# A change to a kernel

A Trainium2 kernel in Tile. Each change is traced through the code before it is run; then its result is given, and at the end why.

## The inputs

From the reference program:

~~~python
D_MODEL = 2048
BATCH = 1
SEQ = 512
DEPTH = 1
CHUNK = 64
N_PREV = 8
N_BAND = N_PREV + 1
MEM_LEN = 256
HEAD_DIM = 128
W_A = 512
CONV_WIDTH = 3
H_B = 8
W_B = H_B * HEAD_DIM
H_M = 4
W_M = H_M * HEAD_DIM
N_BRANCH = 3
MAX_REL = 256
EPS = 1e-6
SPLIT_SIZES = (W_A, W_A, W_A, W_A,
               W_B, W_B, W_B, W_B,
               W_M, W_M,
               D_MODEL, D_MODEL, D_MODEL)
N_IN = sum(SPLIT_SIZES)
kernel_name = "hybrid_gated_conv_chunkattn_memory"
_drawn_inputs = setup_inputs
def setup_inputs(seed: int = 0) -> dict:
    key = jax.random.key(seed)
    ks = jax.random.split(key, 20)
    f32 = jnp.float32
    nrm = lambda k, shape, scale: jax.random.normal(k, shape, f32) * scale
    return {
        "x": nrm(ks[0], (BATCH, SEQ, D_MODEL), 1.0),
        "mem": nrm(ks[1], (BATCH, MEM_LEN, D_MODEL), 1.0),
        "norm_g": 1.0 + nrm(ks[2], (DEPTH, D_MODEL), 0.02),
        "w_in": nrm(ks[3], (DEPTH, D_MODEL, N_IN), D_MODEL ** -0.5),
        "b_gate": nrm(ks[4], (DEPTH, N_BRANCH, D_MODEL), 0.02),
        "conv_w": nrm(ks[5], (DEPTH, CONV_WIDTH, W_A), CONV_WIDTH ** -0.5),
        "q_norm_g": 1.0 + nrm(ks[6], (DEPTH, HEAD_DIM), 0.02),
        "k_norm_g": 1.0 + nrm(ks[7], (DEPTH, HEAD_DIM), 0.02),
        "rel_table": nrm(ks[8], (DEPTH, 2 * MAX_REL + 1, H_B), 0.5),
        "mem_norm_g": 1.0 + nrm(ks[9], (DEPTH, D_MODEL), 0.02),
        "w_mem_kv": nrm(ks[10], (DEPTH, D_MODEL, 2 * W_M), D_MODEL ** -0.5),
        "mq_norm_g": 1.0 + nrm(ks[11], (DEPTH, HEAD_DIM), 0.02),
        "mk_norm_g": 1.0 + nrm(ks[12], (DEPTH, HEAD_DIM), 0.02),
        "w_branch_a": nrm(ks[13], (DEPTH, W_A, D_MODEL), W_A ** -0.5),
        "w_branch_b": nrm(ks[14], (DEPTH, W_B, D_MODEL), W_B ** -0.5),
        "w_branch_m": nrm(ks[15], (DEPTH, W_M, D_MODEL), W_M ** -0.5),
        "w_out": nrm(ks[16], (DEPTH, D_MODEL, D_MODEL), (2.0 * DEPTH * D_MODEL) ** -0.5),
    }
def setup_inputs(seed=0):
    import zlib
    import numpy as np
    out = dict(_drawn_inputs(seed))
    spreads = {}
    factors = {'norm_g': 5.846,
     'b_gate': 8.0,
     'q_norm_g': 64.0,
     'k_norm_g': 64.0,
     'rel_table': 35.968,
     'mem_norm_g': 64.0,
     'mq_norm_g': 64.0,
     'mk_norm_g': 64.0}
    for name, (base, spread) in spreads.items():
        noise = np.random.default_rng([zlib.crc32(name.encode()), seed]).standard_normal(out[name].shape)
        drawn = base * np.exp(spread * noise) if base else spread * noise
        out[name] = __import__('jax').numpy.asarray(drawn.astype(out[name].dtype))
    for name, factor in factors.items():
        out[name] = (out[name] * factor).astype(out[name].dtype)
    return out
~~~

## The kernel

This version passes the check below.

~~~python
from contextlib import ExitStack
import numpy as np
import concourse.bass as bass
import concourse.tile as tile
from concourse import mybir
from concourse.masks import make_identity
from concourse._compat import with_exitstack
F32 = mybir.dt.float32
F32R = mybir.dt.float32r
BF16 = mybir.dt.bfloat16
AF = mybir.ActivationFunctionType
ALU = mybir.AluOpType
AX = mybir.AxisListType
PSUM = bass.MemoryType.PSUM
P = 128
D = 2048
S = 512
MEM = 256
NK = D // P
NT = S // P
NMT = MEM // P
DH = 128
HB = 8
HM = 4
KB = 2
EPS = 1e-6
NEG = -1.0e30
ZLEN = 639
A_B, A_C, A_X, A_Z = 0, 512, 1024, 1536
C_Q, C_K, C_V, C_BZ = 2048, 3072, 4096, 5120
C_MQ, C_MZ = 6144, 6656
G_A, G_B, G_M = 7168, 9216, 11264
@with_exitstack
def trunk_layer(ctx: ExitStack, tc, x, mem, gx, gm, w_in, w_kv, bg, cw, hg, relz, w_a, w_b, w_m, w_o, out):
    nc = tc.nc
    cst = ctx.enter_context(tc.tile_pool(name="cst", bufs=1))
    big = ctx.enter_context(tc.tile_pool(name="big", bufs=1))
    wst = ctx.enter_context(tc.tile_pool(name="wst", bufs=2))
    tmp = ctx.enter_context(tc.tile_pool(name="tmp", bufs=2))
    sml = ctx.enter_context(tc.tile_pool(name="sml", bufs=4))
    ps_mm = ctx.enter_context(tc.tile_pool(name="ps_mm", bufs=4, space=PSUM))
    ps_at = ctx.enter_context(tc.tile_pool(name="ps_at", bufs=1, space=PSUM))
    dram = ctx.enter_context(tc.tile_pool(name="dram", bufs=2, space=bass.MemoryType.DRAM))
    ident = cst.tile([P, P], F32, name="ident")
    make_identity(nc, ident)
    mhalf = cst.tile([P, 8], F32, name="mhalf")
    nc.vector.memset(mhalf, -0.5)
    gm_sb = cst.tile([P, NK], F32, name="gm_sb")
    gx_sb = cst.tile([P, NK], F32, name="gx_sb")
    bg_sb = cst.tile([P, 3, NK], F32, name="bg_sb")
    cw_sb = cst.tile([P, 3, 4], F32, name="cw_sb")
    hg_sb = cst.tile([P, 4], F32, name="hg_sb")
    def unit_tile(i, name, dtype=F32):
        return big.tile([P, 4, S], dtype, tag=f"u{i}", name=name)
    def rstd_of(ss, n, scale, name):
        v = sml.tile([P, n], F32, tag="rv", name=f"v_{name}")
        nc.vector.tensor_scalar(v, ss, scale, EPS, ALU.mult, ALU.add)
        r = sml.tile([P, n], F32, tag="rr", name=f"r_{name}")
        nc.gpsimd.tensor_tensor(r, v, mhalf[:, :n], op=ALU.pow)
        t = sml.tile([P, n], F32, tag="rt", name=f"t_{name}")
        nc.vector.tensor_mul(t, r, r)
        nc.vector.tensor_mul(t, t, v)
        nc.vector.tensor_scalar(t, t, -0.5, 1.5, ALU.mult, ALU.add)
        nc.vector.tensor_mul(r, r, t)
        return r
    def norm_tile(src, t, u, g_sb, put, name):
        xt = big.tile([P, D], F32, tag=f"u{u}", name=f"{name}{t}")
        nc.sync.dma_start(xt, src[t * P:(t + 1) * P, :])
        ss2 = sml.tile([P, 2], F32, tag="ss2", name=f"ss2_{name}{t}")
        for j in range(2):
            junk = tmp.tile([P, 1024], BF16, tag="hs", name=f"junk_{name}{t}_{j}", bufs=3)
            nc.scalar.activation(junk, xt[:, j * 1024:(j + 1) * 1024], AF.Square, accum_out=ss2[:, j:j + 1])
        ss = sml.tile([P, 1], F32, tag="ss", name=f"ss_{name}{t}")
        nc.vector.tensor_add(ss, ss2[:, 0:1], ss2[:, 1:2])
        r = rstd_of(ss, 1, 1.0 / D, f"{name}{t}")
        nc.vector.tensor_scalar_mul(xt, xt, r)
        for k4 in range(NK // 4):
            pt = ps_at.tile([P, S], F32, tag="Q", name=f"pt_{name}{t}_{k4}")
            for j in range(4):
                k = 4 * k4 + j
                nc.tensor.transpose(pt[:, j * P:(j + 1) * P], xt[:, k * P:(k + 1) * P], ident)
            hs = tmp.tile([P, 4, P], F32, tag="hs", name=f"hs_{name}{t}_{k4}", bufs=3)
            nc.vector.tensor_tensor(
                hs, pt.rearrange("p (j c) -> p j c", j=4),
                g_sb[:, 4 * k4:4 * k4 + 4].unsqueeze(2).broadcast_to([P, 4, P]), op=ALU.mult)
            hi, lo = put(k4, t)
            nc.scalar.copy(hi, hs)
            nc.gpsimd.tensor_tensor(lo, hs, hi.bitcast(F32), op=ALU.subtract)
    def load_w(slab, k0, name):
        raw = wst.tile([P, KB, 512], F32, tag="raw", name=f"raw_{name}_{k0}", bufs=3)
        nc.sync.dma_start(raw, slab[k0 * P:(k0 + KB) * P, :].rearrange("(k p) n -> p k n", p=P))
        hi = wst.tile([P, KB, 512], F32R, tag="whi", name=f"whi_{name}_{k0}")
        nc.scalar.copy(hi, raw)
        lo = wst.tile([P, KB, 512], F32R, tag="wlo", name=f"wlo_{name}_{k0}")
        nc.vector.tensor_tensor(lo, raw, hi.bitcast(F32), op=ALU.subtract)
        return hi, lo
    last_mm = [None]
    def unit(name, slab, nk, act, evac, chan=True, nc_out=4):
        pss = [None] * nc_out
        for k0 in range(0, nk, KB):
            whi, wlo = load_w(slab, k0, name)
            for c in range(nc_out):
                if k0 == 0:
                    pss[c] = ps_mm.tile([P, S], F32, tag="mm", name=f"ps_{name}_{c}")
                cs = slice(c * P, (c + 1) * P)
                for kk in range(KB):
                    k = k0 + kk
                    ahi, alo = act(k)
                    if chan:
                        ops = ((whi[:, kk, cs], ahi), (whi[:, kk, cs], alo), (wlo[:, kk, cs], ahi))
                    else:
                        ops = ((ahi[:, cs], whi[:, kk, :]), (ahi[:, cs], wlo[:, kk, :]), (alo[:, cs], whi[:, kk, :]))
                    for i, (l, r) in enumerate(ops):
                        ins = nc.tensor.matmul(pss[c], l, r, start=(k == 0 and i == 0), stop=(k == nk - 1 and i == 2))
                        if last_mm[0] is not None and k == 0 and i == 0 and c == 0:
                            tc.add_manual_dep(
                                ins.ins, last_mm[0],
                                mybir.DependencyInfo(mybir.DependencyClass.NoSync, mybir.DependencyReason.DATA),
                                reason="units in order")
                if k0 + KB == nk:
                    evac(c, pss[c])
            last_mm[0] = ins.ins.name
    def qk_evac(name, gcol, dst):
        def evac(c, ps):
            raw = tmp.tile([P, 4, DH], F32, tag="hs", name=f"raw_{name}{c}", bufs=3)
            nc.scalar.copy(raw, ps.rearrange("p (h d) -> p h d", h=4))
            sq = tmp.tile([P, 4, DH], F32, tag="sq", name=f"sq_{name}{c}", bufs=1)
            nc.gpsimd.tensor_tensor(sq, raw, raw, op=ALU.mult)
            ss = sml.tile([P, 4], F32, tag="ss4", name=f"ss_{name}{c}")
            nc.vector.tensor_reduce(ss, sq, axis=AX.X, op=ALU.add)
            r = rstd_of(ss, 4, 1.0 / DH, f"{name}{c}")
            nc.vector.tensor_tensor(raw, raw, r.unsqueeze(2).broadcast_to([P, 4, DH]), op=ALU.mult)
            pt = ps_at.tile([P, 4, P], F32, tag="Q", name=f"pq_{name}{c}")
            for h in range(4):
                nc.tensor.transpose(pt[:, h, :], raw[:, h, :], ident)
            nc.scalar.mul(dst[:, :, c * P:(c + 1) * P], pt, gcol)
        return evac
    def split_to(hi, lo, f):
        nc.scalar.copy(hi, f)
        nc.gpsimd.tensor_tensor(lo, f, hi.bitcast(F32), op=ALU.subtract)
    def silu_evac(name, dst):
        def evac(c, ps):
            sg = tmp.tile([P, S], F32, tag="sig", name=f"sl_{name}{c}", bufs=4)
            nc.scalar.activation(sg, ps, AF.Sigmoid)
            nc.vector.tensor_mul(dst[:, c, :], ps, sg)
        return evac
    def attend(name, qT, kT, v_of, nkeys, bias, gate, yhi, ylo):
        po = ps_at.tile([P, S], F32, tag="O", name=f"po_{name}")
        for t in range(NT):
            n = nkeys(t)
            psc = ps_at.tile([P, S], F32, tag="S", name=f"psc_{name}_{t}")
            nc.tensor.matmul(psc[:, :n], qT[:, t * P:(t + 1) * P], kT[:, :n], start=True, stop=True)
            p = tmp.tile([P, S], F32, tag="p", name=f"p_{name}_{t}")
            nm = sml.tile([P, 1], F32, tag="nm", name=f"nm_{name}_{t}")
            rs = sml.tile([P, 1], F32, tag="rs", name=f"rs_{name}_{t}")
            if bias is not None:
                nc.vector.tensor_tensor_reduce(p[:, :n], psc[:, :n], bias[:, S - n:], -1.0, 3.0e38, ALU.add, ALU.min, nm)
                nc.scalar.activation(p[:, :n], p[:, :n], AF.Exp, bias=nm, scale=-1.0, accum_out=rs)
            else:
                nc.vector.tensor_reduce(nm, psc[:, :n], axis=AX.X, op=ALU.max, negate=True)
                nc.scalar.activation(p[:, :n], psc[:, :n], AF.Exp, bias=nm, accum_out=rs)
            ri = sml.tile([P, 1], F32, tag="ri", name=f"ri_{name}_{t}")
            nc.vector.reciprocal(ri, rs)
            nc.vector.tensor_scalar_mul(p[:, :n], p[:, :n], ri)
            ptp = ps_at.tile([P, S], F32, tag="T", name=f"ptp_{name}_{t}")
            for kt in range(n // P):
                nc.tensor.transpose(ptp[:, kt * P:(kt + 1) * P], p[:, kt * P:(kt + 1) * P], ident)
            pT = tmp.tile([P, S], F32, tag="pT", name=f"pT_{name}_{t}")
            nc.scalar.copy(pT[:, :n], ptp[:, :n])
            for kt in range(n // P):
                nc.tensor.matmul(po[:, t * P:(t + 1) * P], v_of(kt), pT[:, kt * P:(kt + 1) * P],
                                 start=(kt == 0), stop=(kt == n // P - 1))
        yf = tmp.tile([P, S], F32, tag="yf", name=f"yf_{name}")
        nc.vector.tensor_mul(yf, po, gate)
        split_to(yhi, ylo, yf)
    nc.sync.dma_start(gm_sb, gm)
    mT = [unit_tile(i, f"memT{i}", F32R).rearrange("p a (b m) -> p (a b) m", m=MEM) for i in range(4)]
    def memT(k):
        return mT[k // 8][:, k % 8, :], mT[2 + k // 8][:, k % 8, :]
    def put_mem(k4, t):
        i, j = k4 // 2, (k4 % 2) * 4
        ts = slice(t * P, (t + 1) * P)
        return mT[i][:, j:j + 4, ts], mT[2 + i][:, j:j + 4, ts]
    for t in range(NMT):
        norm_tile(mem, t, 9 + t, gm_sb, put_mem, "mem")
    nc.sync.dma_start(gx_sb, gx)
    nc.sync.dma_start(hg_sb, hg)
    nc.sync.dma_start(bg_sb, bg)
    nc.sync.dma_start(cw_sb, cw)
    qg = cst.tile([P, 4], F32, name="qg")
    nc.vector.tensor_scalar_mul(qg, hg_sb, float(DH) ** -0.5)
    mkv = unit_tile(4, "mkv")
    mkT = mkv[:, 0:2, :].rearrange("p a (b m) -> p (a b) m", m=MEM)
    mv = mkv[:, 2:4, :]
    unit("mk", w_kv[:, 0:512], NK, memT, qk_evac("mk", hg_sb[:, 3:4], mkT), chan=False, nc_out=NMT)
    h_hi = big.tile([P, NK, S], F32R, tag="hh", name="h_hi")
    h_lo = big.tile([P, NK, S], F32R, tag="hl", name="h_lo")
    def put_h(k4, t):
        ts = slice(t * P, (t + 1) * P)
        return h_hi[:, 4 * k4:4 * k4 + 4, ts], h_lo[:, 4 * k4:4 * k4 + 4, ts]
    def hT(k):
        return h_hi[:, k, :], h_lo[:, k, :]
    for t in range(NT):
        norm_tile(x, t, 9 + t % 2, gx_sb, put_h, "x")
    unit("mv", w_kv[:, 512:1024], NK, memT, lambda c, ps: nc.scalar.copy(mv[:, c, :], ps), chan=False, nc_out=NMT)
    def slab(c0):
        return w_in[:, c0:c0 + 512]
    mq = unit_tile(5, "mq")
    smz = unit_tile(6, "smz")
    unit("mq", slab(C_MQ), NK, hT, qk_evac("mq", qg[:, 2:3], mq), chan=False)
    unit("mz", slab(C_MZ), NK, hT, silu_evac("mz", smz))
    ym_hi, ym_lo = unit_tile(7, "ym_hi", F32R), unit_tile(8, "ym_lo", F32R)
    for h in range(HM):
        attend(f"m{h}", mq[:, h, :], mkT[:, h, :], lambda kt, h=h: mv[:, kt, h * DH:(h + 1) * DH],
               lambda t: MEM, None, smz[:, h, :], ym_hi[:, h, :], ym_lo[:, h, :])
    yb = []
    for g in range(2):
        uq, uk, uv, uz, uh, ul = ((0, 1, 2, 3, 9, 10), (4, 5, 6, 0, 1, 2))[g]
        q_sb, k_sb, v_sb, sbz = (unit_tile(u, f"{n}{g}") for u, n in ((uq, "q"), (uk, "k"), (uv, "v"), (uz, "sbz")))
        unit(f"q{g}", slab(C_Q + 512 * g), NK, hT, qk_evac(f"q{g}", qg[:, 0:1], q_sb), chan=False)
        unit(f"k{g}", slab(C_K + 512 * g), NK, hT, qk_evac(f"k{g}", hg_sb[:, 1:2], k_sb), chan=False)
        unit(f"bz{g}", slab(C_BZ + 512 * g), NK, hT, silu_evac(f"bz{g}", sbz))
        unit(f"v{g}", slab(C_V + 512 * g), NK, hT, lambda c, ps, v=v_sb: nc.scalar.copy(v[:, c, :], ps), chan=False)
        yh, yl = unit_tile(uh, f"yb_hi{g}", F32R), unit_tile(ul, f"yb_lo{g}", F32R)
        yb.append((yh, yl))
        for j in range(4):
            h = 4 * g + j
            bias = tmp.tile([P, S], F32, tag="bias", name=f"bias{h}")
            skew = dram.tile([P, ZLEN], F32, tag="skew", name=f"skew{h}")
            nc.sync.dma_start(skew, relz[h:h + 1, :].broadcast_to([P, ZLEN]))
            nc.sync.dma_start(bias, bass.AP(tensor=skew.tensor, offset=skew.offset + 127, ap=[[ZLEN - 1, P], [1, S]]))
            nc.vector.memset(bias[0:64, S - 64:], NEG)
            attend(f"b{h}", q_sb[:, j, :], k_sb[:, j, :], lambda kt, j=j, v=v_sb: v[:, kt, j * DH:(j + 1) * DH],
                   lambda t: (t + 1) * P, bias, sbz[:, j, :], yh[:, j, :], yl[:, j, :])
    mg = [None] * 4
    def gate_and_branch(br, gi, gc, wbr, nk, act, first, fin):
        sigs = [None] * 4
        def gate_evac(c, ps):
            sigs[c] = tmp.tile([P, S], F32, tag="sig", name=f"sg_{br}_{gi}_{c}", bufs=4)
            j = 4 * gi + c
            bi = "abm".index(br)
            nc.scalar.activation(sigs[c], ps, AF.Sigmoid, bias=bg_sb[:, bi, j:j + 1])
        def branch_evac(c, ps):
            if first:
                nc.vector.tensor_mul(mg[gi][:, c, :], ps, sigs[c])
                return
            nc.vector.tensor_mul(sigs[c], ps, sigs[c])
            nc.gpsimd.tensor_tensor(mg[gi][:, c, :], mg[gi][:, c, :], sigs[c], op=ALU.add)
            if fin is not None:
                split_to(fin[0][:, c, :], fin[1][:, c, :], mg[gi][:, c, :])
        unit(f"g{br}{gi}", slab(gc + 512 * gi), NK, hT, gate_evac)
        unit(f"w{br}{gi}", wbr[:, 512 * gi:512 * (gi + 1)], nk, act, branch_evac)
    def act_b(k):
        return yb[k // 4][0][:, k % 4, :], yb[k // 4][1][:, k % 4, :]
    for gi in range(4):
        mg[gi] = unit_tile((3, 4, 5, 6)[gi], f"mg{gi}")
        gate_and_branch("b", gi, G_B, w_b, HB, act_b, True, None)
    saz = unit_tile(0, "saz")
    unit("az", slab(A_Z), NK, hT, silu_evac("az", saz))
    u_sb = unit_tile(1, "u_sb")
    unit("ac", slab(A_C), NK, hT, lambda c, ps: nc.scalar.copy(u_sb[:, c, :], ps))
    def conv_evac(c, ps):
        u = u_sb[:, c, :]
        nc.vector.tensor_mul(u, ps, u)
        y = tmp.tile([P, S], F32, tag="yf", name=f"cv{c}")
        nc.vector.tensor_scalar_mul(y, u, cw_sb[:, 2, c:c + 1])
        nc.vector.scalar_tensor_tensor(y[:, 1:], u[:, :S - 1], cw_sb[:, 1, c:c + 1], y[:, 1:], ALU.mult, ALU.add)
        nc.vector.scalar_tensor_tensor(y[:, 2:], u[:, :S - 2], cw_sb[:, 0, c:c + 1], y[:, 2:], ALU.mult, ALU.add)
        nc.gpsimd.tensor_tensor(saz[:, c, :], saz[:, c, :], y, op=ALU.mult)
    unit("ax", slab(A_X), NK, hT, conv_evac)
    ya_hi, ya_lo = unit_tile(9, "ya_hi", F32R), unit_tile(10, "ya_lo", F32R)
    def ab_evac(c, ps):
        y = tmp.tile([P, S], F32, tag="yf", name=f"ya{c}")
        nc.vector.tensor_mul(y, ps, saz[:, c, :])
        split_to(ya_hi[:, c, :], ya_lo[:, c, :], y)
    unit("ab", slab(A_B), NK, hT, ab_evac)
    for gi in range(4):
        gate_and_branch("a", gi, G_A, w_a, 4, lambda k: (ya_hi[:, k, :], ya_lo[:, k, :]), False, None)
    mh = []
    for gi in range(4):
        a, b = ((0, 1), (2, 9), (10, 3), (4, 5))[gi]
        mh.append((unit_tile(a, f"mh{gi}", F32R), unit_tile(b, f"ml{gi}", F32R)))
        gate_and_branch("m", gi, G_M, w_m, HM, lambda k: (ym_hi[:, k, :], ym_lo[:, k, :]), False, mh[gi])
    def act_o(k):
        return mh[k // 4][0][:, k % 4, :], mh[k // 4][1][:, k % 4, :]
    for n in range(4):
        ns = slice(512 * n, 512 * (n + 1))
        def o_evac(c, ps, ns=ns, n=n):
            xr = tmp.tile([P, S], F32, tag="hs", name=f"xr{n}_{c}", bufs=3)
            nc.sync.dma_start(xr, x[c * P:(c + 1) * P, ns])
            nc.vector.tensor_add(xr, xr, ps)
            nc.sync.dma_start(out[c * P:(c + 1) * P, ns], xr)
        unit(f"o{n}", w_o[:, ns], NK, act_o, o_evac, chan=False)
_cache = {}
def kernel(x, mem, norm_g, w_in, b_gate, conv_w, q_norm_g, k_norm_g, rel_table,
           mem_norm_g, w_mem_kv, mq_norm_g, mk_norm_g, w_branch_a, w_branch_b, w_branch_m, w_out):
    import concourse.bacc as bacc
    from concourse.bass_utils import run_bass_kernel_spmd as run
    def cols(v, n):
        return np.ascontiguousarray(np.asarray(v).reshape(n, P).T)
    rev = np.asarray(rel_table)[0, ::-1, :].T
    relz = np.concatenate([np.repeat(rev[:, :1], 255, axis=1), rev[:, :384]], axis=1)
    ins = {
        "x": np.asarray(x)[0],
        "mem": np.asarray(mem)[0],
        "gx": cols(norm_g, NK),
        "gm": cols(mem_norm_g, NK),
        "w_in": np.asarray(w_in)[0],
        "w_kv": np.asarray(w_mem_kv)[0],
        "bg": np.asarray(b_gate)[0].reshape(3, NK, P).transpose(2, 0, 1),
        "cw": np.asarray(conv_w)[0].reshape(3, 4, P).transpose(2, 0, 1),
        "hg": np.stack([np.asarray(g)[0] for g in (q_norm_g, k_norm_g, mq_norm_g, mk_norm_g)], axis=1),
        "relz": relz,
        "w_a": np.asarray(w_branch_a)[0],
        "w_b": np.asarray(w_branch_b)[0],
        "w_m": np.asarray(w_branch_m)[0],
        "w_o": np.asarray(w_out)[0],
    }
    nc = bacc.Bacc("TRN2", target_bir_lowering=False, num_devices=1, dynamic_dma_scratch_size=2048)
    arrays, args = {}, []
    for name, a in ins.items():
        a = np.ascontiguousarray(a)
        arrays[f"in_{name}"] = a
        args.append(nc.dram_tensor(f"in_{name}", a.shape, mybir.dt.from_np(a.dtype), kind="ExternalInput").ap())
    args.append(nc.dram_tensor("out_y", (S, D), F32, kind="ExternalOutput").ap())
    with tile.TileContext(nc) as tc:
        trunk_layer(tc, *args)
    r = run(nc, [arrays], core_ids=[0])
    return r.results[0]["out_y"].reshape(1, S, D)
~~~

## The check

Each version is built for the chip and then run in the instruction-level simulator with its race detector on. The run must end, and the outputs must be finite and agree with the reference within bounds. A version can fail by a data race, a semaphore race, a deadlock, NaN or inf, wrong values, a read of memory that it has not written, or a refusal by the build. The simulator fills memory that was never written with NaN and refuses most reads of bytes that still belong to an earlier tile. Tile gives a tile its slot at its first write; tiles of one tag take their slots in the order in which the code first writes them, while other ready work may be reordered; a deadlock over slots is found when the kernel is built.

## Change 1, to the kernel above

~~~diff
--- before.py
+++ after.py
@@ -63,66 +63,82 @@
         nc.vector.tensor_scalar(t, t, -0.5, 1.5, ALU.mult, ALU.add)
         nc.vector.tensor_mul(r, r, t)
         return r
-    def norm_tile(src, t, u, g_sb, put, name):
-        xt = big.tile([P, D], F32, tag=f"u{u}", name=f"{name}{t}")
-        nc.sync.dma_start(xt, src[t * P:(t + 1) * P, :])
-        ss2 = sml.tile([P, 2], F32, tag="ss2", name=f"ss2_{name}{t}")
-        for j in range(2):
-            junk = tmp.tile([P, 1024], BF16, tag="hs", name=f"junk_{name}{t}_{j}", bufs=3)
-            nc.scalar.activation(junk, xt[:, j * 1024:(j + 1) * 1024], AF.Square, accum_out=ss2[:, j:j + 1])
+    def norm_load(src, t, u, name):
+        xt = big.tile([P, 4, S], F32, tag=f"u{u}", name=f"{name}{t}")
+        for j in range(4):
+            nc.sync.dma_start(xt[:, j, :], src[t * P:(t + 1) * P, j * S:(j + 1) * S])
+        return xt
+    def norm_tile(xt, t, g_sb, put, name):
+        ss4 = sml.tile([P, 4], F32, tag="ss4", name=f"ss4_{name}{t}")
+        for j in range(4):
+            junk = tmp.tile([P, S], BF16, tag="sq", name=f"junk_{name}{t}_{j}", bufs=1)
+            nc.scalar.activation(junk, xt[:, j, :], AF.Square, accum_out=ss4[:, j:j + 1])
         ss = sml.tile([P, 1], F32, tag="ss", name=f"ss_{name}{t}")
-        nc.vector.tensor_add(ss, ss2[:, 0:1], ss2[:, 1:2])
+        nc.vector.tensor_reduce(ss, ss4, axis=AX.X, op=ALU.add)
         r = rstd_of(ss, 1, 1.0 / D, f"{name}{t}")
-        nc.vector.tensor_scalar_mul(xt, xt, r)
-        for k4 in range(NK // 4):
+        for k4 in range(4):
+            nc.vector.tensor_scalar_mul(xt[:, k4, :], xt[:, k4, :], r)
             pt = ps_at.tile([P, S], F32, tag="Q", name=f"pt_{name}{t}_{k4}")
             for j in range(4):
-                k = 4 * k4 + j
-                nc.tensor.transpose(pt[:, j * P:(j + 1) * P], xt[:, k * P:(k + 1) * P], ident)
-            hs = tmp.tile([P, 4, P], F32, tag="hs", name=f"hs_{name}{t}_{k4}", bufs=3)
+                nc.tensor.transpose(pt[:, j * P:(j + 1) * P], xt[:, k4, j * P:(j + 1) * P], ident)
+            hs = tmp.tile([P, 4, P], F32, tag="hs", name=f"hs_{name}{t}_{k4}", bufs=4)
             nc.vector.tensor_tensor(
                 hs, pt.rearrange("p (j c) -> p j c", j=4),
                 g_sb[:, 4 * k4:4 * k4 + 4].unsqueeze(2).broadcast_to([P, 4, P]), op=ALU.mult)
             hi, lo = put(k4, t)
             nc.scalar.copy(hi, hs)
             nc.gpsimd.tensor_tensor(lo, hs, hi.bitcast(F32), op=ALU.subtract)
-    def load_w(slab, k0, name):
+    def load_w(slab, k0, name, dst=None):
         raw = wst.tile([P, KB, 512], F32, tag="raw", name=f"raw_{name}_{k0}", bufs=3)
         nc.sync.dma_start(raw, slab[k0 * P:(k0 + KB) * P, :].rearrange("(k p) n -> p k n", p=P))
-        hi = wst.tile([P, KB, 512], F32R, tag="whi", name=f"whi_{name}_{k0}")
+        if dst is None:
+            hi = wst.tile([P, KB, 512], F32R, tag="whi", name=f"whi_{name}_{k0}")
+            lo = wst.tile([P, KB, 512], F32R, tag="wlo", name=f"wlo_{name}_{k0}")
+        else:
+            hi, lo = dst[:, 0:KB, :], dst[:, KB:2 * KB, :]
         nc.scalar.copy(hi, raw)
-        lo = wst.tile([P, KB, 512], F32R, tag="wlo", name=f"wlo_{name}_{k0}")
         nc.vector.tensor_tensor(lo, raw, hi.bitcast(F32), op=ALU.subtract)
         return hi, lo
-    last_mm = [None]
+    later = []
+    def tick():
+        for e in later:
+            e[0] -= 1
+        while later and later[0][0] <= 0:
+            later.pop(0)[1]()
+    def flush():
+        while later:
+            later.pop(0)[1]()
+    prev = [None]
+    order = mybir.DependencyInfo(mybir.DependencyClass.NoSync, mybir.DependencyReason.DATA)
+    def products(ps, c, k0, nk, w, act, chan):
+        whi, wlo = w
+        cs = slice(c * P, (c + 1) * P)
+        for kk in range(KB):
+            k = k0 + kk
+            ahi, alo = act(k)
+            if chan:
+                ops = ((whi[:, kk, cs], ahi), (whi[:, kk, cs], alo), (wlo[:, kk, cs], ahi))
+            else:
+                ops = ((ahi[:, cs], whi[:, kk, :]), (ahi[:, cs], wlo[:, kk, :]), (alo[:, cs], whi[:, kk, :]))
+            for i, (l, r) in enumerate(ops):
+                ins = nc.tensor.matmul(ps, l, r, start=(k == 0 and i == 0), stop=(k == nk - 1 and i == 2))
+                if i == 0 and kk == 0 and prev[0] is not None:
+                    tc.add_manual_dep(ins.ins, prev[0], order, reason="products in order")
+        prev[0] = ins.ins.name
+        tick()
     def unit(name, slab, nk, act, evac, chan=True, nc_out=4):
         pss = [None] * nc_out
         for k0 in range(0, nk, KB):
-            whi, wlo = load_w(slab, k0, name)
+            w = load_w(slab, k0, name)
             for c in range(nc_out):
                 if k0 == 0:
                     pss[c] = ps_mm.tile([P, S], F32, tag="mm", name=f"ps_{name}_{c}")
-                cs = slice(c * P, (c + 1) * P)
-                for kk in range(KB):
-                    k = k0 + kk
-                    ahi, alo = act(k)
-                    if chan:
-                        ops = ((whi[:, kk, cs], ahi), (whi[:, kk, cs], alo), (wlo[:, kk, cs], ahi))
-                    else:
-                        ops = ((ahi[:, cs], whi[:, kk, :]), (ahi[:, cs], wlo[:, kk, :]), (alo[:, cs], whi[:, kk, :]))
-                    for i, (l, r) in enumerate(ops):
-                        ins = nc.tensor.matmul(pss[c], l, r, start=(k == 0 and i == 0), stop=(k == nk - 1 and i == 2))
-                        if last_mm[0] is not None and k == 0 and i == 0 and c == 0:
-                            tc.add_manual_dep(
-                                ins.ins, last_mm[0],
-                                mybir.DependencyInfo(mybir.DependencyClass.NoSync, mybir.DependencyReason.DATA),
-                                reason="units in order")
+                products(pss[c], c, k0, nk, w, act, chan)
                 if k0 + KB == nk:
                     evac(c, pss[c])
-            last_mm[0] = ins.ins.name
     def qk_evac(name, gcol, dst):
         def evac(c, ps):
-            raw = tmp.tile([P, 4, DH], F32, tag="hs", name=f"raw_{name}{c}", bufs=3)
+            raw = tmp.tile([P, 4, DH], F32, tag="hs", name=f"raw_{name}{c}", bufs=4)
             nc.scalar.copy(raw, ps.rearrange("p (h d) -> p h d", h=4))
             sq = tmp.tile([P, 4, DH], F32, tag="sq", name=f"sq_{name}{c}", bufs=1)
             nc.gpsimd.tensor_tensor(sq, raw, raw, op=ALU.mult)
@@ -130,10 +146,12 @@
             nc.vector.tensor_reduce(ss, sq, axis=AX.X, op=ALU.add)
             r = rstd_of(ss, 4, 1.0 / DH, f"{name}{c}")
             nc.vector.tensor_tensor(raw, raw, r.unsqueeze(2).broadcast_to([P, 4, DH]), op=ALU.mult)
-            pt = ps_at.tile([P, 4, P], F32, tag="Q", name=f"pq_{name}{c}")
-            for h in range(4):
-                nc.tensor.transpose(pt[:, h, :], raw[:, h, :], ident)
-            nc.scalar.mul(dst[:, :, c * P:(c + 1) * P], pt, gcol)
+            def turn():
+                pt = ps_at.tile([P, 4, P], F32, tag="Q", name=f"pq_{name}{c}")
+                for h in range(4):
+                    nc.tensor.transpose(pt[:, h, :], raw[:, h, :], ident)
+                nc.scalar.mul(dst[:, :, c * P:(c + 1) * P], pt, gcol)
+            later.append([6, turn])
         return evac
     def split_to(hi, lo, f):
         nc.scalar.copy(hi, f)
@@ -173,26 +191,7 @@
         yf = tmp.tile([P, S], F32, tag="yf", name=f"yf_{name}")
         nc.vector.tensor_mul(yf, po, gate)
         split_to(yhi, ylo, yf)
-    nc.sync.dma_start(gm_sb, gm)
-    mT = [unit_tile(i, f"memT{i}", F32R).rearrange("p a (b m) -> p (a b) m", m=MEM) for i in range(4)]
-    def memT(k):
-        return mT[k // 8][:, k % 8, :], mT[2 + k // 8][:, k % 8, :]
-    def put_mem(k4, t):
-        i, j = k4 // 2, (k4 % 2) * 4
-        ts = slice(t * P, (t + 1) * P)
-        return mT[i][:, j:j + 4, ts], mT[2 + i][:, j:j + 4, ts]
-    for t in range(NMT):
-        norm_tile(mem, t, 9 + t, gm_sb, put_mem, "mem")
     nc.sync.dma_start(gx_sb, gx)
-    nc.sync.dma_start(hg_sb, hg)
-    nc.sync.dma_start(bg_sb, bg)
-    nc.sync.dma_start(cw_sb, cw)
-    qg = cst.tile([P, 4], F32, name="qg")
-    nc.vector.tensor_scalar_mul(qg, hg_sb, float(DH) ** -0.5)
-    mkv = unit_tile(4, "mkv")
-    mkT = mkv[:, 0:2, :].rearrange("p a (b m) -> p (a b) m", m=MEM)
-    mv = mkv[:, 2:4, :]
-    unit("mk", w_kv[:, 0:512], NK, memT, qk_evac("mk", hg_sb[:, 3:4], mkT), chan=False, nc_out=NMT)
     h_hi = big.tile([P, NK, S], F32R, tag="hh", name="h_hi")
     h_lo = big.tile([P, NK, S], F32R, tag="hl", name="h_lo")
     def put_h(k4, t):
@@ -200,27 +199,44 @@
         return h_hi[:, 4 * k4:4 * k4 + 4, ts], h_lo[:, 4 * k4:4 * k4 + 4, ts]
     def hT(k):
         return h_hi[:, k, :], h_lo[:, k, :]
-    for t in range(NT):
-        norm_tile(x, t, 9 + t % 2, gx_sb, put_h, "x")
-    unit("mv", w_kv[:, 512:1024], NK, memT, lambda c, ps: nc.scalar.copy(mv[:, c, :], ps), chan=False, nc_out=NMT)
     def slab(c0):
         return w_in[:, c0:c0 + 512]
-    mq = unit_tile(5, "mq")
-    smz = unit_tile(6, "smz")
-    unit("mq", slab(C_MQ), NK, hT, qk_evac("mq", qg[:, 2:3], mq), chan=False)
-    unit("mz", slab(C_MZ), NK, hT, silu_evac("mz", smz))
-    ym_hi, ym_lo = unit_tile(7, "ym_hi", F32R), unit_tile(8, "ym_lo", F32R)
-    for h in range(HM):
-        attend(f"m{h}", mq[:, h, :], mkT[:, h, :], lambda kt, h=h: mv[:, kt, h * DH:(h + 1) * DH],
-               lambda t: MEM, None, smz[:, h, :], ym_hi[:, h, :], ym_lo[:, h, :])
+    xts = [norm_load(x, 0, 6, "x")]
+    norm_tile(xts[0], 0, gx_sb, put_h, "x")
+    w0 = []
+    for i in range(NK // KB):
+        dst = None if i < 2 else unit_tile(i - 2, f"w0_{i}", F32R)
+        w0.append(load_w(slab(C_V), i * KB, "v0", dst))
+        if i in (2, 4, 6):
+            t = i // 2
+            xts.append(norm_load(x, t, (6, 7, 8, 6)[t], "x"))
+            if t == 1:
+                nc.sync.dma_start(gm_sb, gm)
+                nc.sync.dma_start(hg_sb, hg)
+                nc.sync.dma_start(bg_sb, bg)
+                nc.sync.dma_start(cw_sb, cw)
+    qg = cst.tile([P, 4], F32, name="qg")
+    nc.vector.tensor_scalar_mul(qg, hg_sb, float(DH) ** -0.5)
+    v_sb = [unit_tile(9, "v0"), None]
+    for t in range(NT):
+        ps = ps_mm.tile([P, S], F32, tag="mm", name=f"ps_v0_{t}")
+        for i in range(NK // KB):
+            products(ps, t, i * KB, NK, w0[i], hT, False)
+            if i == 0 and t + 1 < NT:
+                norm_tile(xts[t + 1], t + 1, gx_sb, put_h, "x")
+        nc.scalar.copy(v_sb[0][:, t, :], ps)
     yb = []
-    for g in range(2):
-        uq, uk, uv, uz, uh, ul = ((0, 1, 2, 3, 9, 10), (4, 5, 6, 0, 1, 2))[g]
-        q_sb, k_sb, v_sb, sbz = (unit_tile(u, f"{n}{g}") for u, n in ((uq, "q"), (uk, "k"), (uv, "v"), (uz, "sbz")))
+    def band(g, uq, uk, uz, uh, ul, uv=None):
+        if uv is not None:
+            v_sb[g] = unit_tile(uv, f"v{g}")
+            unit(f"v{g}", slab(C_V + 512 * g), NK, hT, lambda c, ps: nc.scalar.copy(v_sb[g][:, c, :], ps), chan=False)
+        q_sb = unit_tile(uq, f"q{g}")
         unit(f"q{g}", slab(C_Q + 512 * g), NK, hT, qk_evac(f"q{g}", qg[:, 0:1], q_sb), chan=False)
+        k_sb = unit_tile(uk, f"k{g}")
         unit(f"k{g}", slab(C_K + 512 * g), NK, hT, qk_evac(f"k{g}", hg_sb[:, 1:2], k_sb), chan=False)
+        sbz = unit_tile(uz, f"sbz{g}")
         unit(f"bz{g}", slab(C_BZ + 512 * g), NK, hT, silu_evac(f"bz{g}", sbz))
-        unit(f"v{g}", slab(C_V + 512 * g), NK, hT, lambda c, ps, v=v_sb: nc.scalar.copy(v[:, c, :], ps), chan=False)
+        flush()
         yh, yl = unit_tile(uh, f"yb_hi{g}", F32R), unit_tile(ul, f"yb_lo{g}", F32R)
         yb.append((yh, yl))
         for j in range(4):
@@ -230,8 +246,35 @@
             nc.sync.dma_start(skew, relz[h:h + 1, :].broadcast_to([P, ZLEN]))
             nc.sync.dma_start(bias, bass.AP(tensor=skew.tensor, offset=skew.offset + 127, ap=[[ZLEN - 1, P], [1, S]]))
             nc.vector.memset(bias[0:64, S - 64:], NEG)
-            attend(f"b{h}", q_sb[:, j, :], k_sb[:, j, :], lambda kt, j=j, v=v_sb: v[:, kt, j * DH:(j + 1) * DH],
+            attend(f"b{h}", q_sb[:, j, :], k_sb[:, j, :], lambda kt, j=j: v_sb[g][:, kt, j * DH:(j + 1) * DH],
                    lambda t: (t + 1) * P, bias, sbz[:, j, :], yh[:, j, :], yl[:, j, :])
+    band(0, 0, 1, 2, 3, 4)
+    band(1, 6, 7, 8, 0, 1, uv=5)
+    mq = unit_tile(10, "mq")
+    unit("mq", slab(C_MQ), NK, hT, qk_evac("mq", qg[:, 2:3], mq), chan=False)
+    def put_mem(k4, t):
+        i, j = k4 // 2, (k4 % 2) * 4
+        ts = slice(t * P, (t + 1) * P)
+        return mT[i][:, j:j + 4, ts], mT[2 + i][:, j:j + 4, ts]
+    def memT(k):
+        return mT[k // 8][:, k % 8, :], mT[2 + k // 8][:, k % 8, :]
+    mts = [norm_load(mem, 0, 9, "mem")]
+    mT = [unit_tile(5 + i, f"memT{i}", F32R).rearrange("p a (b m) -> p (a b) m", m=MEM) for i in range(4)]
+    norm_tile(mts[0], 0, gm_sb, put_mem, "mem")
+    mts.append(norm_load(mem, 1, 9, "mem"))
+    norm_tile(mts[1], 1, gm_sb, put_mem, "mem")
+    smz = unit_tile(2, "smz")
+    unit("mz", slab(C_MZ), NK, hT, silu_evac("mz", smz))
+    mkv = unit_tile(9, "mkv")
+    mkT = mkv[:, 0:2, :].rearrange("p a (b m) -> p (a b) m", m=MEM)
+    mv = mkv[:, 2:4, :]
+    unit("mk", w_kv[:, 0:512], NK, memT, qk_evac("mk", hg_sb[:, 3:4], mkT), chan=False, nc_out=NMT)
+    unit("mv", w_kv[:, 512:1024], NK, memT, lambda c, ps: nc.scalar.copy(mv[:, c, :], ps), chan=False, nc_out=NMT)
+    flush()
+    ym_hi, ym_lo = unit_tile(5, "ym_hi", F32R), unit_tile(6, "ym_lo", F32R)
+    for h in range(HM):
+        attend(f"m{h}", mq[:, h, :], mkT[:, h, :], lambda kt, h=h: mv[:, kt, h * DH:(h + 1) * DH],
+               lambda t: MEM, None, smz[:, h, :], ym_hi[:, h, :], ym_lo[:, h, :])
     mg = [None] * 4
     def gate_and_branch(br, gi, gc, wbr, nk, act, first, fin):
         sigs = [None] * 4
@@ -253,7 +296,7 @@
     def act_b(k):
         return yb[k // 4][0][:, k % 4, :], yb[k // 4][1][:, k % 4, :]
     for gi in range(4):
-        mg[gi] = unit_tile((3, 4, 5, 6)[gi], f"mg{gi}")
+        mg[gi] = unit_tile((7, 8, 9, 10)[gi], f"mg{gi}")
         gate_and_branch("b", gi, G_B, w_b, HB, act_b, True, None)
     saz = unit_tile(0, "saz")
     unit("az", slab(A_Z), NK, hT, silu_evac("az", saz))
@@ -268,7 +311,7 @@
         nc.vector.scalar_tensor_tensor(y[:, 2:], u[:, :S - 2], cw_sb[:, 0, c:c + 1], y[:, 2:], ALU.mult, ALU.add)
         nc.gpsimd.tensor_tensor(saz[:, c, :], saz[:, c, :], y, op=ALU.mult)
     unit("ax", slab(A_X), NK, hT, conv_evac)
-    ya_hi, ya_lo = unit_tile(9, "ya_hi", F32R), unit_tile(10, "ya_lo", F32R)
+    ya_hi, ya_lo = unit_tile(3, "ya_hi", F32R), unit_tile(4, "ya_lo", F32R)
     def ab_evac(c, ps):
         y = tmp.tile([P, S], F32, tag="yf", name=f"ya{c}")
         nc.vector.tensor_mul(y, ps, saz[:, c, :])
@@ -278,18 +321,18 @@
         gate_and_branch("a", gi, G_A, w_a, 4, lambda k: (ya_hi[:, k, :], ya_lo[:, k, :]), False, None)
     mh = []
     for gi in range(4):
-        a, b = ((0, 1), (2, 9), (10, 3), (4, 5))[gi]
+        a, b = ((0, 1), (2, 3), (4, 7), (8, 9))[gi]
         mh.append((unit_tile(a, f"mh{gi}", F32R), unit_tile(b, f"ml{gi}", F32R)))
         gate_and_branch("m", gi, G_M, w_m, HM, lambda k: (ym_hi[:, k, :], ym_lo[:, k, :]), False, mh[gi])
     def act_o(k):
         return mh[k // 4][0][:, k % 4, :], mh[k // 4][1][:, k % 4, :]
     for n in range(4):
         ns = slice(512 * n, 512 * (n + 1))
-        def o_evac(c, ps, ns=ns, n=n):
-            xr = tmp.tile([P, S], F32, tag="hs", name=f"xr{n}_{c}", bufs=3)
-            nc.sync.dma_start(xr, x[c * P:(c + 1) * P, ns])
-            nc.vector.tensor_add(xr, xr, ps)
-            nc.sync.dma_start(out[c * P:(c + 1) * P, ns], xr)
+        xr = unit_tile((6, 10)[n % 2], f"xr{n}")
+        nc.sync.dma_start(xr, x[:, ns].rearrange("(t p) n -> p t n", p=P))
+        def o_evac(c, ps, ns=ns, xr=xr):
+            nc.vector.tensor_add(xr[:, c, :], xr[:, c, :], ps)
+            nc.sync.dma_start(out[c * P:(c + 1) * P, ns], xr[:, c, :])
         unit(f"o{n}", w_o[:, ns], NK, act_o, o_evac, chan=False)
 _cache = {}
 def kernel(x, mem, norm_g, w_in, b_gate, conv_w, q_norm_g, k_norm_g, rel_table,
~~~

### Trace

1. Hunks, in the diff's order:
 - `norm_load`/`norm_tile`: the x and mem tiles become [P,4,S] loaded by four DMAs. Junk moves to tag `sq` (bufs 1), sums go to `ss4`, and `hs` becomes bufs=4.
 - `load_w`: optional `dst`, with hi and lo in halves of one unit tile.
 - `later`, `tick`, `flush`: deferred closures.
 - `products`: the matmul body, ordered by `prev`, ticking once per call. `unit` calls it.
 - `qk_evac`: the transposes into tag `Q` and the `scalar.mul` go into `turn`, with count 6.
 - Start of the body: the mem work is removed, x comes first, and the v0 weights stay resident in u0..u5 and two `whi`/`wlo` pairs.
 - `band(g, …)`: v0 in u9, a flush after bz, new unit numbers.
 - The memory branch moves after the bands: mq, mem norm, mz, mk, mv, flush, attend.
 - mg, ya and mh are renumbered. `xr` becomes a unit tile per n, on u6 or u10.

2. Space. big: 11 × 8192 + 2 × 32768 = 155648 B. wst: 3 × 4096 + 4 × 4096 = 28672. tmp: hs 8192, sq 2048, sig 8192, p, pT, yf and bias 4096 each = 34816. cst is about 1 KB, and sml has 8 tags × 4 × 32 = 1024. The sum is about 221150. Of 229376 B, less 2048 for `dynamic_dma_scratch_size=2048`, 227328 remain. About 6 KB is free. PSUM is 4 + 4 banks, as before.

3. Early x and weights. x0 sits on u6 and `norm_tile` finishes with it in code before x3 is loaded on u6 at i=6. x1 is on u7 and x2 on u8. Does any resident weight collide? i=2..7 take u0..u5, while i=0,1 hold both `whi` and both `wlo` slots. The next `load_w` without `dst` belongs to unit q0, after t=3, i=7, so no third `whi` tile is asked for while both are live.

4. The v0 loop. At t=0, i=0 the matmul reads `ahi[:, cs]`, columns 0..127, written by `norm_tile(xts[0], 0, …)`. Then `norm_tile(xts[1], 1, …)` writes columns 128..255, which t=1 reads. At t=2 the call for tile 3 is made, and at t=3 `t + 1 < NT` is false. Each column block has its writer earlier in the code. The chain through `prev` only points backwards in the code, so by itself it makes no cycle. start holds at k=0, i=0 and stop at k=15, i=2.

5. Operands of the new lines. `tensor_reduce(ss, ss4, axis=AX.X)` is SBUF to SBUF along the free axis on VectorE. The Square ACTIVATE writes bf16 to SBUF with an fp32 accumulator. `gm_sb`, `hg_sb`, `bg_sb` and `cw_sb` are loaded at i=2, ahead of `qg`. `mT` is assigned before `put_mem` is first called. GpSimd still touches only SBUF, which the Trainium skill's PSUM page requires.

6. Unit lifetimes. q0, k0, sbz0 take u0..u2 after the v0 products. yb0 is on u3, u4; v1 on u5; q1, k1, sbz1 on u6..u8; yb1 on u0, u1 after q0, k0. mem0 and mem1 use u9 in turn, after v0's last read in band 0. memT takes u5..u8 after band 1. smz is on u2, mkv on u9, ym on u5, u6 after mv. mg takes u7..u10. mh and ml use u4, u7 at gi=2 (mg0 is last read at gi=0) and u8, u9 at gi=3 (mg1 and mg2 are finished). `xr` uses u6 and u10 after the m branch. None of these overlap.

7. The deferred turns inside a band. How many `hs` tiles live at once? In unit q0's last pass (k0=14), raw0 is appended with 6. Products c=1,2,3 bring it to 3, and the list then reads 3,4,5,6. In unit k0 the third product brings raw0 to 0 and its turn is emitted. The others follow on the fourth, fifth and sixth products. Four raw tiles live, `hs` has four slots, and no other `hs` tile is written before the turns. The k unit's turns go out in bz the same way, and `flush()` empties the list. This pattern fits exactly, with no spare slot.

8. The same after mq. Unit mq ends with the list at 3,4,5,6, and raw_mq0..3 are all live because their transposes are still unemitted. The next code is not a unit: `norm_load`, then `norm_tile(mts[0], 0, gm_sb, put_mem, "mem")`. Is there a tick or flush between? `tick()` is called only in `products`, and `flush()` stands in `band` (earlier) and after unit mv (later). `norm_tile` calls neither.

9. `norm_tile` for mem0, k4=0, writes `pt_mem0_0` (tag `Q`, bufs 1), then `hs_mem0_0` (tag `hs`, bufs=4). That is a fifth `hs` tile while raw_mq0..3 hold all four slots. Its first write waits for one of them to be released.

10. What releases raw_mq0? Its last reader is `nc.tensor.transpose(pt[:, h, :], raw[:, h, :], ident)` inside `turn`, emitted at the third product of unit mz. Could the scheduler run that transpose early, since its input is ready? It writes `pq_mq0`, also tag `Q` with one slot, whose first write follows those of pt_mem0_0 to pt_mem1_3 in code. Tiles of one tag are first written in code order, so `pq_mq0` cannot pass `pt_mem0_0`.

11. And `pt_mem0_0` is freed only after `nc.vector.tensor_tensor(hs, pt…)` reads it, which is the very instruction waiting for an `hs` slot. The cycle is: hs_mem0_0 needs a raw_mq slot, that release needs pq_mq0, pq_mq0 needs `Q` after pt_mem0_0, and pt_mem0_0 needs hs_mem0_0 to be written. No reordering opens it, since both tags are full and ordered.

12. Remaining places. Unit mk appends two turns, emitted during mv, and `flush()` precedes the attend that reads mkT. In `o_evac`, the add into `xr[:, c, :]` follows the load and precedes the store by data dependence.

13. Weighing: the only fault found is the slot cycle between `hs` and `Q` at the mem norm after mq. It depends on counts fixed in the code, so it is certain, and it should be found when the kernel is built, before any value is computed. The forecast is a deadlock.

Verdict before the run: it deadlocks (chance of passing: 3 in 100).

### Result

The version deadlocked.

~~~text
DeadlockException: Deadlock detected!
Tile mem1_3735 (needed by I-3736, InstDMACopy from kernel.py::69) is waiting for a slot of tag 'u9' of pool 'big' (bufs=1); all of that tag's slots are held by mem0_3666.
Tile pt_mem0_1_3706 (needed by I-3707, InstMatmult from kernel.py::83) is waiting for a slot of tag 'Q' of pool 'ps_at' (bufs=1); all of that tag's slots are held by pt_mem0_0_3696.
Tile hs_mem0_0_3701 (needed by I-3702, InstTensorTensor from kernel.py::85) is waiting for a slot of tag 'hs' of pool 'tmp' (bufs=4); all of that tag's slots are held by raw_mq0_3584, raw_mq1_3606, raw_mq2_3628, raw_mq3_3650.
Tile whi_mk_4_4122 (needed by I-4124, InstTensorCopy from kernel.py::99) is waiting for a slot of tag 'whi' of pool 'wst' (bufs=2); all of that tag's slots are held by whi_mk_0_4084, whi_mk_2_4104.
Tile raw_mk_10_4174 (needed by I-4175, InstDMACopy from kernel.py::93) is waiting for a slot of tag 'raw' of pool 'wst' (bufs=3); all of that tag's slots are held by raw_mk_4_4120, raw_mk_6_4138, raw_mk_8_4156.
If the tiles on a line above must be live at the same time, raise bufs= for their tag or give some of them another tag.
  line 369, in kernel: with tile.TileContext(nc) as tc:
~~~

## Trying a fix

Steps 8 to 11 found this cycle: `hs_mem0_0_3701` waits for `hs` (bufs=4), held by `raw_mq0_3584` to `raw_mq3_3650`, while `pt_mem0_0_3696` holds `Q`. The four turns must be emitted before `norm_tile` writes either tag; a flush after unit mq supplies that without another slot.

~~~diff
--- before.py
+++ after.py
@@ -253,4 +253,5 @@
     mq = unit_tile(10, "mq")
     unit("mq", slab(C_MQ), NK, hT, qk_evac("mq", qg[:, 2:3], mq), chan=False)
+    flush()
     def put_mem(k4, t):
         i, j = k4 // 2, (k4 % 2) * 4
~~~

The flush writes `pq_mq0` to `pq_mq3` before `pt_mem0_0`, so each raw tile's last read no longer stands behind the mem norm and `hs` frees up. mq is the only tile on u10 by then, so the earlier emission meets no new occupant. No space is added. The two mk turns still go out in mv, with no other `hs` tile between. What remains is a fault later in the renumbered units that the deadlock hid; recounting their lifetimes shows none. Chance of passing: 93 in 100.

The patched version passed the check.

The pass confirms that the flush after mq opens the cycle, and the check found no second fault behind it; the patched version was not run on a chip. It cures the fault and gives up the delay of mq's turns behind later products, while the other units keep theirs. "must be emitted before" is too strong: by the code, a fifth `hs` slot, 2048 B of the 6 KB free, would also break the cycle; no run tested it.

## Why change 1 failed

The deciding rule is the check's own: tiles of one tag are first written in code order. A deferred turn therefore takes its place in `Q` where it is emitted, and the slots that it reads stay held until then.

Before the change, `qk_evac` emitted its transposes at once, so no raw tile was left waiting for `Q` behind code that follows the unit.

On a chip. The build stops while the instructions are being ordered, so no program exists and nothing reaches a chip.

The trace in hindsight. The forecast was right, and steps 8 to 11 decided it. The recount agrees: without the flush the `mq` turns would first go out at the third product of `mz`, with eight `pt_mem` tiles ahead of `pq_mq0`. Step 7's fit of four `raw` tiles inside a band and step 6's slot lifetimes are supported by the pass of the patched version, which keeps those lines.

To carry over. When work is deferred into closures run by a tick or flush, list at every place where other code follows what is still pending, which slots it holds, and whether that code first writes the same tags ahead of the deferred instructions that would free them.
